# A change to a kernel

A Trainium2 kernel in raw Bass. Each change is traced through the code before it is run; then its result is given, and at the end why.

## The inputs

From the reference program:

~~~python
D_MODEL = 1024
BATCH = 1
SEQ = 1024
DEPTH = 1
N_MIXERS = 2
N_SB_LAYERS = (DEPTH + N_MIXERS - 1) // N_MIXERS
N_NSA_LAYERS = DEPTH // N_MIXERS
N_HEADS = 16
HEAD_DIM = 64
MIX_WIDTH = N_HEADS * HEAD_DIM
N_KV_HEADS = 4
GROUP = N_HEADS // N_KV_HEADS
SB_IN = 3 * MIX_WIDTH
NSA_IN = MIX_WIDTH + 6 * N_KV_HEADS * HEAD_DIM + 3 * N_HEADS
D_FF = ((8 * D_MODEL + 2) // 3 + 255) // 256 * 256
PLE_DIM = 256
Q_BLOCK = 128
REL_BUCKETS = 32
REL_MAX_DIST = 128
CMP_LEN = 32
CMP_STRIDE = 16
CMP_HIDDEN = 256
SEL_LEN = 64
SEL_TOPK = 16
WINDOW = 512
FORCED_SCORE = 100.0
EPS = 1e-6
_first_inputs = first_inputs
_narrow_inputs = first_inputs
EXPAND = 2
D_INNER = EXPAND * D_MODEL
D_CONV = D_INNER // 2
D_RET = D_INNER - D_CONV
RET_HEADS = 4
RET_QK_DIM = 256
RET_V_DIM = D_RET // RET_HEADS
CONV_WIDTH = 31
CHUNK = 128
ROPE_BASE = 10000.0
NORM_EPS = 1e-6
N_IN = 3 * D_CONV + 2 * RET_HEADS * RET_QK_DIM + 2 * D_RET
_first_inputs_2 = second_inputs
CHUNK_3 = 64
def setup_inputs(seed=0):
    out = dict(first_inputs(seed))
    for name, value in second_inputs(seed + 1).items():
        if name != "x":
            out[name + "_2"] = value
    for name, value in third_inputs(seed + 2).items():
        if name != "x":
            out[name + "_3"] = value
    return out
def setup_inputs(seed=0):
    import zlib
    import numpy as np
    out = dict(_drawn_inputs(seed))
    spreads = {}
    factors = {'conv_b_3': 2.71, 'ple_norm_w_3': 4.004}
    for name, (base, spread) in spreads.items():
        noise = np.random.default_rng([zlib.crc32(name.encode()), seed]).standard_normal(out[name].shape)
        drawn = base * np.exp(spread * noise) if base else spread * noise
        out[name] = __import__('jax').numpy.asarray(drawn.astype(out[name].dtype))
    for name, factor in factors.items():
        out[name] = (out[name] * factor).astype(out[name].dtype)
    return out
~~~

## The kernel

This version passes the check below. Parts that the changes do not touch are left out, as marked.

~~~python
from contextlib import ExitStack
import numpy as np
import concourse.bass as bass
from concourse import mybir
P = 128
D = 1024
KT = D // P
T = 1024
HALF = T // 2
F32 = mybir.dt.float32
F32R = mybir.dt.float32r
ACT = mybir.ActivationFunctionType
# ... lines 13 to 22 left out
CHUNKS = T // P
# ... lines 24 to 32 left out
SSD_HEADS, SSD_P, SSD_GROUPS, SSD_N = 16, 64, 4, 128
SSD_TAPS = 4
XBC_FIRST = 6
PHASES = [
# ... lines 37 to 42 left out
    ("ssd_out", 4, 2, 4), ("glu", 1, 16, 80),
# ... lines 44 to 132 left out
for _name in ("gate1", "s5_u", "xbc_first", "s5_z", "ssd_z", "xbc", "z_last", "ssd_out", "gate3"):
# ... lines 134 to 182 left out
class Count:
# ... lines 184 to 187 left out
    def value(self, more=0):
        return self.b + more if self.i is None else self.i * self.c + (self.b + more)
    def double(self, more=0):
        return 2 * self.b + more if self.i is None else self.i * (2 * self.c) + (2 * self.b + more)
    def half(self, more=0):
        if self.i is None:
# ... lines 194 to 200 left out
def build(nc, ins, out, last=None):
# ... lines 202 to 206 left out
    with ctx:
        sems = {}
        def S(name):
            if name not in sems:
                sems[name] = ctx.enter_context(nc.semaphore(name))
            return sems[name]
# ... lines 213 to 227 left out
        dt = sb("dt", [P, CHUNKS, SSD_HEADS])
        da = sb("da", [P, CHUNKS, SSD_HEADS])
        msum = sb("msum", [P, 2 * P])
        with ExitStack() as st:
            rv = sb("rv", [P, 6, CHUNKS], F32, st)
            gs = sb("gs", [P, 2, 2, KT], F32, st)
            gg = sb("gg", [P, KT], F32, st)
            vm = sb("vm", [P, CHUNKS], F32, st)
        dtmp = sb("dtmp", [P, CHUNKS, SSD_HEADS])
# ... lines 237 to 258 left out
        with ExitStack() as st:
# ... lines 260 to 262 left out
            vtok = sb("vtok", [P, 2, CHUNKS, 2 * P], F32, st)
# ... lines 264 to 295 left out
        with ExitStack() as st:
# ... lines 297 to 299 left out
            vt = sb("vt", [P, CHUNKS, 2 * P], F32, st)
# ... lines 301 to 310 left out
            cv = sb("cv", [P, KT, T], F32, st)
            yh = sb("yh", [P, 4, T], F32R, st)
            yl = sb("yl", [P, 4, T], F32R, st)
            yt = sb("yt", [P, 2, HALF], F32, st)
        with ExitStack() as st:
            spill = sb("spill", [P, 2, T], F32, st)
            xc = sb("xc", [P, 2, T + 16], F32, st)
            s5t = sb("s5t", [P, 2, 4, S5_TAU, S5_H], F32, st)
            pb = sb("pb", [P, 2, 4, S5_TAU, S5_H], F32, st)
            w1 = sb("w1", [P, 2, 2, 4, P], F32, st)
            dt_rows = w1[0:SSD_HEADS, 0, :, :, :].rearrange("p c q n -> p (c q n)")
            w3 = sb("w3", [P, 2, 8, S5_TAU, S5_H], F32, st)
            s5q = sb("s5q", [P, 2, S5_PAIRS, S5_RUN], F32, st)
            gm = sb("gm", [P, 8, S5_H], F32, st)
            b0 = sb("b0", [P, 2, 4, S5_H], F32, st)
            bm = sb("bm", [P, 2, 4, S5_H], F32, st)
            bc = sb("bc", [P, KT, 4, 4, S5_H], F32, st)
            u5 = sb("u5", [P, S5_GROUPS, S5_BLOCKS], F32, st)
            dec = sb("dec", [P, 3, CHUNKS, SSD_HEADS], F32, st)
        s5 = h[:, :, :].rearrange("p k t -> p (k t)").rearrange("p (c q b) -> p c q b", c=2, q=S5_PAIRS)
        with ExitStack() as st:
            f = sb("f", [P, 2, 16, P], F32, st)
            zf = sb("zf", [P, 2, KT, P], F32, st)
            xt = sb("xt", [P, D], F32, st)
            bt = sb("bt", [P, SSD_GROUPS * P], F32, st)
            xd = sb("xd", [P, D], F32, st)
            xe = sb("xe", [P, D], F32, st)
            csb = sb("csb", [P, SSD_HEADS, P], F32, st)
            lt = sb("lt", [P, SSD_HEADS, P], F32, st)
            z_tiles = [xd, xe]
            sm = sb("sm", [P, SSD_GROUPS, P], F32, st)
            state = sb("state", [P, D], F32, st)
            ys = sb("ys", [P, D], F32, st)
            dd = sb("dd", [P, KT, P], F32, st)
            gz = sb("gz", [P, D], F32, st)
            sq2 = sb("sq2", [P, D], F32, st)
        with ExitStack() as st:
            y5 = sb("y5", [P, 2, T], F32, st)
            yg = sb("yg", [P, 2, T], F32, st)
            y5h = sb("y5h", [P, KT, T], F32R, st)
            y5l = sb("y5l", [P, KT, T], F32R, st)
        with ExitStack() as st:
            z5 = sb("z5", [P, 2, T], F32, st)
            sig5 = sb("sig5", [P, 2, HALF], F32, st)
            vt5 = sb("vt5", [P, 2, HALF], F32, st)
        vh, vl = xh[:, 0:4, :], xl[:, 0:4, :]
        gate_spill = dram("gate_spill", [2, KT, P, T])
        conv_spill = dram("conv_spill", [KT, P, T])
        spills = dram("spills", [3 * KT + 16, P, T])
        y_spill = dram("y_spill", [D, S5_TAU, S5_BLOCKS])
        cs_rows = dram("cs_rows", [P, P])
        h_spill = dram("h_spill", [P, KT, T])
# ... lines 363 to 368 stand in the diff
            return Count(None, c, b) if isinstance(i, int) else Count(i, c, b)
        def turns(eng, n):
            yield 0
            with eng.Fori(1, n) as i:
                yield i
        STEPS = 8 * PAIRS
        def width(g):
            return (g % 8 + 1) * P
        def parts(g):
            return range(1 if width(g) <= HALF else 2)
        def part_width(g, c):
            return min(HALF, width(g) - c * HALF)
        def parts_before(g, c=0):
            return sum(2 * len(parts(s)) for s in range(g)) + 2 * c
        def xbc_unit(e):
            return units("xbc_first") + 2 * e if e < XBC_FIRST else units("xbc") + 2 * (e - XBC_FIRST)
        def xbc_panel(e):
            return panels("xbc_first") + e if e < XBC_FIRST else panels("xbc") + (e - XBC_FIRST)
        def turn_unit(name, kind, i):
            return units(name) + TURN_UNIT[kind, i]
        def ret_unit(kind, hd):
            return units("ret") + RET_UNIT[kind, hd]
        def ret_panel(kind, hd):
            return panels("ret") + RET_PANEL[kind, hd]
        def a_unit(key):
            return units("attn") + ATTN_UNIT[key]
        def a_panel(key):
            return panels("attn") + ATTN_PANEL[key[:2]]
        def evicted(eng, unit):
            eng.wait_ge(S(f"bank_free{unit.b % 2}"), unit.half(1))
        def produced(eng, unit):
            eng.wait_ge(S("unit_done"), unit.value(1))
        def all_evicted(eng, name):
            for b in range(2):
                eng.wait_ge(S(f"bank_free{b}"), (UNIT0[name] + TURNS[name] * UNITS[name]) // 2)
        @block.sync
        def _(sp):
            for s in range(2):
                sp.dma_start(raw[:, s].rearrange("p k n -> p (k n)"), wstream[s]).then_inc(S(f"panel_in{s}"), 16)
            def stream(first, last):
                with sp.Fori(first // 2, last // 2) as i:
                    for s in range(2):
                        sp.wait_ge(S("panel_split"), i * 4 + (2 * s - 2))
                        sp.dma_start(raw[:, s].rearrange("p k n -> p (k n)"), wstream[i * 2 + s]).then_inc(
                            S(f"panel_in{s}"), 16)
            def stream_one(q):
                sp.wait_ge(S("panel_split"), split_count(q - 2, 1))
                sp.dma_start(raw[:, q % 2].rearrange("p k n -> p (k n)"), wstream[q]).then_inc(
                    S(f"panel_in{q % 2}"), 16)
            def stream_around(first, last):
                for p in SPLIT_TOGETHER:
                    if p + 4 <= last:
# ... lines 421 to 428 left out
            else:
# ... lines 430 to 442 left out
                        sp.dma_start(u5[tau * S5_H:(tau + 1) * S5_H, :, :], u_channels[:, :, tau, :]
                                     ).then_inc(S("u5_in"), 16)
                    stream_one(q)
                q2 = PANEL0["ssd_out"] + 2
                stream(q1 + 6, q2)
                for c in range(CHUNKS):
                    if c:
                        sp.wait_ge(S("lt_spans"), 4 * c)
                    else:
                        sp.wait_ge(S("cs_stored"), 16)
                        sp.wait_ge(S("pc_ready"), KT)
                    sp.dma_start(csb[:, :, :].rearrange("p h t -> p (h t)"),
                                 cs_rows.rearrange("(c h) t -> c (h t)", c=CHUNKS)[c:c + 1].broadcast_to(
                                     [P, SSD_HEADS * P])).then_inc(S("csb_in"), 16)
                    for m in range(2 if c == 0 else 0):
                        sp.wait_ge(S(f"spilled{m}"), 16 * 19)
                    if c >= 2:
                        sp.wait_ge(S("gz_ready"), c - 1)
                    t = slice(c * P, (c + 1) * P)
                    sp.dma_start(f[:, c % 2], spills[3 * KT:3 * KT + 16, :, t].rearrange("k p t -> p k t")
                                 ).then_inc(S(f"f_in{c % 2}"), 16)
                    for m in range(2 if c == 0 else 0):
                        sp.wait_ge(S(f"spilled{m}"), 16 * 20)
                    sp.dma_start(zf[:, c % 2], spills[2 * KT:3 * KT, :, t].rearrange("k p t -> p k t")
                                 ).then_inc(S(f"z_in{c % 2}"), 16)
                    if c == 1:
                        sp.wait_ge(S("s5_added"), KT)
                        for tau in range(S5_TAU):
                            sp.dma_start(y_spill.rearrange("(g h) t b -> h g t b", h=S5_H)[:, D // S5_H - 8:, tau, :],
                                         u5[tau * S5_H:(tau + 1) * S5_H, D // S5_H - 8:, :]).then_inc(S("y_last"), 16)
                stream(q2, n_panels)
            sp.wait_ge(S("stored"), 128)
        @block.gpsimd
        def _(pool):
            nc.gpsimd.memset(eps[:, :], EPS).then_inc(S("eps"), 1)
            def split(panel, freed, back, gains=None, halves=range(2)):
                slot = panel.b % 2
                pool.wait_ge(S(f"panel_in{slot}"), panel.half(1) * 16)
                if gains is not None:
                    pool.wait_ge(S("setup"), 32)
                    nc.gpsimd.tensor_tensor(raw[:, slot], raw[:, slot],
                                            col(gains, 0, KT).unsqueeze(2).broadcast_to([P, KT, P]), ALU.mult
                                            ).then_inc(S("panel_weighed"), 1)
                if gains is not None:
                    pool.wait_ge(S("panel_weighed"), Count(panel.i, panel.c, panel.b - PANEL0["ssd_out"]).value(1))
                for part in halves:
                    k = slice(part * SLABS, (part + 1) * SLABS)
                    if freed is not None and part == 0:
                        pool.wait_ge(S("unit_half"), freed.value(-back))
                    if freed is not None and part == 1:
                        pool.wait_ge(S("unit_done"), freed.value())
                    nc.gpsimd.tensor_copy(wh[:, slot, k], raw[:, slot, k]).then_inc(S("panel_high"), 1)
# ... lines 495 to 500 stand in the diff
                    for m in range(PANELS[name]):
                        if PANEL0[name] + m in SPLIT_TOGETHER:
                            order[m:m + 2] = [(m, [0]), (m + 1, [0])]
                            order[m + 2:m + 2] = [(m, [1]), (m + 1, [1])]
                for m, halves in order:
# ... lines 506 to 511 stand in the diff
                return PANEL_UNITS[name][m]
            before = [(None, 0), (None, 0)]
            for name in run:
                n, dp = TURNS[name], PANELS[name]
                assert dp % 2 == 0 and PANEL0[name] % 2 == 0
                turn(name, None, before)
                if n > 1:
                    for i in range(1, n):
                        last = None if i == 1 else i - 1
                        turn(name, i, [(units(name, i) + (freed_after(name, last, dp - 2 + m) - UNITS[name]),
                                        PANEL_BACK[name][dp - 2 + m]) for m in range(2)])
                before = [(units(name) + ((n - 1) * UNITS[name] + PANEL_UNITS[name][dp - 2 + m]),
                           PANEL_BACK[name][dp - 2 + m]) for m in range(2)]
        @block.tensor
        def _(pe):
            def mm3(o, lh, ll, rh, rl, start, stop, signal_half=False, shared=False):
                mm = nc.tensor.matmul(o, lh, rh, start=start, stop=False, skip_group_check=shared)
                if signal_half:
                    mm.then_inc(S("unit_half"), 1)
                nc.tensor.matmul(o, lh, rl, start=False, stop=False, skip_group_check=shared)
                return nc.tensor.matmul(o, ll, rh, start=False, stop=stop, skip_group_check=shared)
            def v_unit(unit, panel, u):
                bank_free(unit)
                for half in range(2):
                    split_done(panel + 1, half)
                    for q in range(2):
                        t = slice((2 * u + q) * P, (2 * u + q + 1) * P)
                        for k in range(half * SLABS, (half + 1) * SLABS):
                            mm = mm3(banks[u % 2][:, q * 256:(q + 1) * 256], xh[:, k, t], xl[:, k, t],
                                     wh[:, :, k, :], wl[:, :, k, :], q == 0 and k == 0, k == KT - 1, shared=True)
                    mm.then_inc(S("unit_done" if half else "unit_half"), 1)
            def bank_free(unit):
                if unit.i is not None or unit.b >= 2:
                    pe.wait_ge(S(f"bank_free{unit.b % 2}"), unit.half())
            def split_done(panel, part):
                pe.wait_ge(S("panel_split"), split_count(panel.b, part) if panel.i is None else panel.double(part + 1))
            def tile(unit, slot, slabs, rhs, between=None, split=None, panel=None):
                for th in range(2):
                    if th and between is not None:
                        between()
                    bank_free(unit + th)
                    for n, (slab, (rh, rl)) in enumerate(zip(slabs, rhs)):
                        if panel is not None and th == 0 and slab % SLABS == 0:
                            split_done(panel, slab // SLABS)
                        if split is not None:
                            pe.wait_ge(S("norm_low"), SPLIT0[split] + th * KT + n + 1)
                        t = slice(th * HALF, (th + 1) * HALF)
                        mm = mm3(banks[th][:, :], wh[:, slot, slab, :], wl[:, slot, slab, :],
                                 rh[:, t], rl[:, t], n == 0, n == len(slabs) - 1)
                        if n == len(slabs) // 2 - 1:
                            mm.then_inc(S("unit_half"), 1)
                    mm.then_inc(S("unit_done"), 1)
# ... lines 564 to 652 left out
            def norm_sum(name, k):
# ... lines 654 to 668 left out
                for a, (x, weights, to) in enumerate(parts):
                    sums = banks[4][:, to].rearrange("p (n c) -> p n c", c=KT)
                    for c in range(CHUNKS):
# ... lines 672 to 675 left out
            def norm_spread(name, row, bank, sem):
                pe.wait_ge(S("norm_inv"), SECOND_NO[name] + 1)
                for c in range(CHUNKS):
                    mm = nc.tensor.matmul(banks[bank + c // 4][:, c % 4 * P:(c % 4 + 1) * P],
                                          rv[:, row, c:c + 1].broadcast_to([P, P]), M["ident"], start=True, stop=True)
# ... lines 681 to 686 left out
            def out_two(unit, panel, high, low, norm=None, second=None, sums_at=None):
                for n in range(KT):
                    if norm is not None and sums_at is None and n >= 3:
                        norm_sum(norm, n - 3)
                    if norm is not None and n == sums_at:
# ... lines 692 to 805 left out
            if "ffn_first" in run:
# ... lines 807 to 809 left out
                def hidden(unit, panel, split=None):
                    if split is not None:
                        first_pair(unit, panel, split)
                    for m in range(2 if split is not None else 0, 4):
# ... lines 814 to 961 left out
            def hidden_and_out(name, high, low, sem, norm, in_high=xh, in_low=xl, split=None):
                for kind, i in TURN_ORDER:
                    unit, panel = turn_unit(name, kind, i), panels(name) + TURN_PANEL[kind, i]
                    if kind == "in":
                        if split is not None and i == 0:
# ... lines 967 to 979 left out
            if "s5_u" in run:
# ... lines 981 to 1001 left out
                def dt_turn():
                    for th in range(2):
                        evicted(pe, units("dt") + th)
                    for c in range(CHUNKS):
                        mm = nc.tensor.transpose(banks[2][:, c * SSD_HEADS:(c + 1) * SSD_HEADS],
                                                 dt_rows[:, c * P:(c + 1) * P], M["ident"][0:SSD_HEADS, 0:SSD_HEADS])
                    mm.then_inc(S("dt_step"), 1)
                def dec_sum():
                    pe.wait_ge(S("da_ready"), 1)
                    for r, name in enumerate(("upto", "after", "ones")):
                        mm = nc.tensor.matmul(banks[3][:, r * P:(r + 1) * P], M[name],
                                              da[:, :, :].rearrange("p c h -> p (c h)"), start=True, stop=True)
                    mm.then_inc(S("dec_sum"), 1)
                def cs_turn():
                    pe.wait_ge(S("cs_kept"), 1)
                    nc.tensor.transpose(banks[2][:, 0:P], dtmp[:, :, :].rearrange("p c h -> p (c h)"), M["ident"]
                                        ).then_inc(S("dec_sum"), 1)
                def within_xbc(e):
                    n = S5_OUT_AFTER.get(e - 2)
                    if n is not None:
                        s5_outputs(n)
                    if e == DT_TURN:
                        dt_turn()
                    if e == DEC_SUM:
                        dec_sum()
                for e in range(XBC_FIRST, 16):
                    tile_x(xbc_unit(e), xbc_panel(e), between=lambda: within_xbc(e))
                for m in range(2):
                    def within_z():
                        if m == 0:
                            cs_turn()
                        s5_outputs(6 + m)
                    tile_x(units("z_last") + 2 * m, panels("z_last") + m, between=within_z)
            def ssd_turn_x(c):
                pe.wait_ge(S(f"f_in{c % 2}"), (c // 2 + 1) * 16)
                if c:
                    pe.wait_ge(S("xt_ready"), c)
                for q in range(8):
                    mm = nc.tensor.transpose(banks[q // 4][:, q % 4 * P:(q % 4 + 1) * P], f[:, c % 2, q, :], M["ident"])
                mm.then_inc(S("x_turned"), 1)
            def ssd_turn_b(c):
                if c:
                    pe.wait_ge(S("state_ready"), c + 1)
                for q in range(SSD_GROUPS):
                    mm = nc.tensor.transpose(banks[6][:, q * P:(q + 1) * P], f[:, c % 2, 8 + q, :], M["ident"])
                mm.then_inc(S("b_turned"), 1)
            def ssd_scores(c):
                for g in range(SSD_GROUPS):
                    mm = nc.tensor.matmul(banks[4][:, g * P:(g + 1) * P], f[:, c % 2, 8 + g, :], f[:, c % 2, 12 + g, :],
                                          start=True, stop=True)
                mm.then_inc(S("bc_done"), 1)
            def ssd_direct(c):
                if c:
                    pe.wait_ge(S("gz_ready"), c)
                else:
                    pe.wait_ge(S("dd_ready"), 1)
                for q in range(KT):
# ... lines 1059 to 1064 stand in the diff
                    mm = nc.tensor.matmul(banks[2 + hd // 8][:, hd % 8 * SSD_P:(hd % 8 + 1) * SSD_P], lt[:, hd, :],
                                          xd[:, hd * SSD_P:(hd + 1) * SSD_P], start=False, stop=True,
                                          skip_group_check=True)
                mm.then_inc(S("intra_done"), 1)
            def ssd_inter(c):
                pe.wait_ge(S("state_ready"), c + 1)
                pe.wait_ge(S("sm_ready"), c + 1)
                for g in range(SSD_GROUPS):
                    mm = nc.tensor.matmul(banks[4 + g // 2][:, g % 2 * 256:(g % 2 + 1) * 256], f[:, c % 2, 12 + g, :],
                                          state[:, g * 256:(g + 1) * 256], start=True, stop=True)
                mm.then_inc(S("inter_done"), 1)
            def ssd_new(c):
                pe.wait_ge(S("xe_ready"), c + 1)
                pe.wait_ge(S("bt_ready"), c + 1)
                if c:
                    pe.wait_ge(S("gn_ready"), c)
                for g in range(SSD_GROUPS):
                    mm = nc.tensor.matmul(banks[6 + g // 2][:, g % 2 * 256:(g % 2 + 1) * 256],
                                          bt[:, g * P:(g + 1) * P], xe[:, g * 256:(g + 1) * 256],
                                          start=True, stop=True)
                mm.then_inc(S("new_done"), 1)
            def ssd_turn_y(c):
                pe.wait_ge(S("ys_ready"), c + 1)
                for q in range(8):
                    mm = nc.tensor.transpose(banks[2 + q // 4][:, q % 4 * P:(q % 4 + 1) * P],
                                             ys[:, q * P:(q + 1) * P], M["ident"])
                mm.then_inc(S("y_turned"), 1)
            def ssd_sums(c):
                pe.wait_ge(S("state_ready"), c + 2)
                pe.wait_ge(S("ssd_square"), c + 1)
                for m in range(2):
                    mm = nc.tensor.matmul(banks[7][:, :], M["ones"],
                                          sq2[:, :].rearrange("p (g m t) -> p g m t", g=SSD_GROUPS, m=2)[:, :, m, :],
                                          start=m == 0, stop=m == 1)
                mm.then_inc(S("ssd_sum"), 1)
            def ssd_out_half(m, th):
                bank_free(units("ssd_out") + pair_unit(m, th))
                t = slice(th * HALF, (th + 1) * HALF)
                for k in range(KT):
                    mm = mm3(banks[m][:, :], wh[:, m, k, :], wl[:, m, k, :], xh[:, k, t], xl[:, k, t], k == 0, k == KT - 1)
                    if k == SLABS - 1:
                        mm.then_inc(S("unit_half"), 1)
                mm.then_inc(S("unit_done"), 1)
            if "ssd_out" in run:
                all_evicted(pe, "z_last")
                pe.wait_ge(S("dec_ready"), 1)
                ssd_turn_x(0)
                pe.wait_ge(S("s5_added"), KT)
                ssd_scores(0)
                ssd_turn_b(0)
                ssd_direct(0)
                for c in range(CHUNKS):
# ... lines 1117 to 1121 left out
                    if c + 1 < CHUNKS:
                        ssd_turn_x(c + 1)
                    ssd_turn_y(c)
                    if c + 1 < CHUNKS:
# ... lines 1126 to 1128 left out
                split_done(panels("ssd_out") + 1, 1)
                pe.wait_ge(S("ssd_low"), CHUNKS // 2)
                ssd_out_half(0, 0)
                ssd_sums(CHUNKS - 1)
                ssd_out_half(1, 0)
                pe.wait_ge(S("ssd_low"), CHUNKS)
                for m in range(2):
                    ssd_out_half(m, 1)
                with pe.Fori(1, TURNS["ssd_out"]) as i:
                    for m in range(2):
                        tile_x(units("ssd_out", i) + 2 * m, panels("ssd_out", i) + m)
# ... lines 1140 to 1146 left out
        def _(act):
# ... lines 1148 to 1155 left out
            def norm_square(name, k, src=h, tile=None):
                tile = k if tile is None else tile
# ... lines 1158 to 1167 left out
            def norm_root(name):
# ... lines 1169 to 1179 left out
                A(rv[:, 0, :], banks[4][:, 0:CHUNKS], ACT.Sqrt, bias=eps[:, 0:1], scale=1.0 / D
# ... lines 1181 to 1391 left out
            def ret_v(hd, half, unit=None):
                for u in (2 * half, 2 * half + 1) if unit is None else (2 * half + unit,):
# ... lines 1394 to 1519 left out
            if "s5_u" in run:
# ... lines 1521 to 1640 left out
                A(dec[:, :, :, :].rearrange("p r c h -> p (r c h)"), banks[3][:, 0:3 * P], ACT.Exp
                  ).then_inc(S("dec_ready"), 1)
            def ssd_take_x(c):
                act.wait_ge(S("x_turned"), c + 1)
                if c:
                    act.wait_ge(S("xd_ready"), c)
                for q in range(2):
                    mm = A(xt[:, q * 512:(q + 1) * 512], banks[q][:, :], ACT.Copy)
                mm.then_inc(S("xt_ready"), 1)
            def ssd_exp(c):
                if c == 0:
                    act.wait_ge(S("y_stored"), (KT - 1) * S5_TAU * 16)
                else:
                    act.wait_ge(S("intra_done"), c)
# ... lines 1655 to 1663 left out
            def ssd_take_b(c):
                act.wait_ge(S("b_turned"), c + 1)
                if c:
                    act.wait_ge(S("new_done"), c)
# ... lines 1668 to 1683 left out
            if "ssd_out" in run:
# ... lines 1685 to 1689 left out
                for c in range(CHUNKS):
                    if c + 1 < CHUNKS:
# ... lines 1692 to 1697 left out
            if "glu" in run:
                act.wait_ge(S("ssd_low"), CHUNKS)
# ... lines 1700 to 1718 left out
                all_evicted(act, "ssd_out")
# ... lines 1720 to 1755 left out
        def _(dve):
# ... lines 1757 to 1779 left out
            def norm_inverse(name):
# ... lines 1781 to 1784 left out
                V.tensor_tensor(rv[:, 2, :], rv[:, 2, :], banks[4][:, KT:KT + CHUNKS], ALU.mult
# ... lines 1786 to 1832 left out
            def add_tiles(unit, gates=None, half_way=None, norm=None, then=None):
                for n in range(KT):
                    if n == KT // 2 and half_way is not None:
                        half_way()
                    for th in range(2):
                        t = slice(th * HALF, (th + 1) * HALF)
                        produced(dve, unit + (2 * n + th))
                        if gates is None:
# ... lines 1841 to 1845 left out
                    if norm is not None and n:
                        norm_add(norm, n - 1)
                    if then is not None:
# ... lines 1849 to 1953 left out
            if "ffn_first" in run:
# ... lines 1955 to 1961 left out
                def hidden(unit, gh_before, parity, first=False):
                    for m in range(2):
                        paired = first and m == 0
                        for th in range(2):
                            if paired and th == 0:
                                continue
                            if m or unit.i is not None:
# ... lines 1969 to 2120 left out
            def shift_values(hd, u):
                v, mean = vt[:, 2 * u:2 * u + 2, :], vm[:, 2 * u:2 * u + 2]
                dve.wait_ge(S("v_centered"), 8 * hd + 2 * u + 1)
                V.scalar_tensor_tensor(v, mean.unsqueeze(2).broadcast_to([P, 2, RET_DIM]), -1.0 / RET_DIM, v, ALU.mult,
# ... lines 2125 to 2246 left out
            if "s5_u" in run:
# ... lines 2248 to 2255 left out
                def powers(n, first):
                    r = []
                    for c in range(2):
                        q = s5p[:, c, first:first + S5_TAU, 4 * n:4 * n + 4]
                        q = q if first else q[:, ::-1]
                        r.append(q.rearrange("p a q -> p q a").unsqueeze(3).broadcast_to([P, 4, S5_TAU, S5_H]))
                    return r
                def over_tau(t):
                    return [x.unsqueeze(2).broadcast_to([P, 4, S5_TAU, S5_H]) for x in t]
                def s5_kernel(n):
                    if n:
                        dve.wait_ge(S("gm_done"), n)
                    q = [s5c[:, c, 4 * n:4 * n + 4].unsqueeze(2).broadcast_to([P, 4, S5_H]) for c in range(2)]
# ... lines 2269 to 2307 left out
                def within_run(j):
                    shape = [P, 2, S5_PAIRS, S5_RUNS]
                    a = [powers_a[:, c, :, 0:1].unsqueeze(1).broadcast_to(shape) for c in range(2)]
                    advance(runs[:, :, :, :, j], runs[:, :, :, :, j - 1], a, shape)
                def next_run(g):
                    shape = [P, 2, S5_PAIRS, S5_RUN]
                    a = [powers_a[:, c].unsqueeze(1).broadcast_to(shape) for c in range(2)]
                    advance(runs[:, :, :, g, :], runs[:, :, :, g - 1, S5_RUN - 1:S5_RUN].broadcast_to(shape), a, shape,
# ... lines 2316 to 2318 left out
                while m < S5_RUN:
                    last_ = [s5q[:, c, :, m - 1:m].broadcast_to([P, S5_PAIRS, m]) for c in range(2)]
                    tmp = [t[:, 0:S5_PAIRS * m].rearrange("p (q j) -> p q j", j=m) for t in flat5]
                    complex_product(link, [s5q[:, c, :, m:2 * m] for c in range(2)],
                                    [s5q[:, c, :, 0:m] for c in range(2)], last_, tmp)
                    m *= 2
                dve.wait_ge(S("bc_in"), 16)
                s5_kernel(0)
                def xbc_taps(e):
                    m = e % 2
                    dve.wait_ge(S("x_first"), e + 1)
                    for k in range(1, SSD_TAPS):
                        w = col("conv_w_3", e * SSD_TAPS + k)
                        o, a_in = spill[:, m, :], xc[:, m, k:k + T]
                        if k > 1:
                            dve.wait_ge(S("x_step"), 2 * e + k - 1)
                        V.scalar_tensor_tensor(o, a_in, w, o, ALU.mult, ALU.add).then_inc(
                            S("x_step" if k < SSD_TAPS - 1 else "xo_ready"), 1)
                def step_widths():
                    dve.wait_ge(S("dt_step"), 6)
                    V.scalar_tensor_tensor(dt[:, :, :], dt[:, :, :], 0.0, dtmp[:, :, :], ALU.max, ALU.add
                                           ).then_inc(S("dt_step"), 1)
                    dve.wait_ge(S("dt_step"), 7)
                    V.scalar_tensor_tensor(da[:, :, :], dt[:, :, :], -1.0,
                                           expA[:, :].unsqueeze(1).broadcast_to([P, CHUNKS, SSD_HEADS]), ALU.mult,
                                           ALU.mult).then_inc(S("da_ready"), 1)
                dve.wait_ge(S("zeroed"), 3)
                for e in range(XBC_FIRST):
                    xbc_taps(e)
                for n in range(KT):
                    if n + 1 < KT:
                        s5_kernel(n + 1)
                    if n:
                        s5_local(n - 1)
                s5_local(KT - 1)
                s5_product(0)
                dve.wait_ge(S("s5_stored"), KT)
                link(V.tensor_copy(powers_a, s5q[:, :, :, :]))
                for j in range(1, S5_RUN):
                    within_run(j)
                for g in range(1, 4):
                    next_run(g)
                for e in range(XBC_FIRST, 16):
                    xbc_taps(e)
                    if e < XBC_FIRST + 2:
                        for g in range(2):
                            next_run(4 + 2 * (e - XBC_FIRST) + g)
                    if e in S5_ADD_AFTER:
                        s5_add(S5_ADD_AFTER[e])
                    if S5_OUT_AFTER.get(e):
                        s5_product(S5_OUT_AFTER[e])
                    if e == DT_TURN:
                        dve.wait_ge(S("dt_step"), 1)
                        V.tensor_tensor(dt[:, :, :], banks[2][:, 0:P].rearrange("p (c h) -> p c h", h=SSD_HEADS),
                                        col("dt_bias_3", 0, 16).unsqueeze(1).broadcast_to([P, CHUNKS, SSD_HEADS]), ALU.add
                                        ).then_inc(S("dt_step"), 1)
# ... lines 2375 to 2403 stand in the diff
                                M["upto"].unsqueeze(1).broadcast_to([P, SSD_GROUPS, P]), ALU.mult
                                ).then_inc(S("sm_ready"), 1)
            def ssd_weights(c):
                dve.wait_ge(S("sm_ready"), c + 1)
                for g in range(SSD_GROUPS):
                    dve.wait_ge(S("lt_ready"), 4 * c + g + 1)
                    l4 = lt[:, 4 * g:4 * g + 4, :]
                    V.tensor_tensor(l4, l4, sm[:, g, :].unsqueeze(1).broadcast_to([P, 4, P]), ALU.mult
                                    ).then_inc(S("w_masked"), 1)
            def ssd_output(c):
                dve.wait_ge(S("inter_done"), c + 1)
                if c:
                    dve.wait_ge(S("y_turned"), c)
                for q in range(2):
                    mm = V.tensor_tensor(heads(ys, q), banks[4 + q][:, :].rearrange("p (h d) -> p h d", d=SSD_P),
                                         per_head(dec[:, 0, c, :], q), ALU.mult)
                link(mm)
                dve.wait_ge(S("intra_done"), c + 1)
                for q in range(2):
                    y = ys[:, q * 512:(q + 1) * 512]
                    mm = V.tensor_tensor(y, y, banks[2 + q][:, :], ALU.add)
                mm.then_inc(S("ys_ready"), 1)
            def ssd_state(c):
                for q in range(2):
                    mm = V.tensor_tensor(heads(state, q), heads(state, q), per_head(dec[:, 2, c, :], q), ALU.mult)
                link(mm)
                dve.wait_ge(S("new_done"), c + 1)
                for q in range(2):
                    y = state[:, q * 512:(q + 1) * 512]
                    mm = V.tensor_tensor(y, y, banks[6 + q][:, :], ALU.add)
                mm.then_inc(S("state_ready"), 1)
            gz8 = gz[:, :].rearrange("p (k t) -> p k t", t=P)
            gz4 = gz[:, :].rearrange("p (g m t) -> p g m t", g=SSD_GROUPS, t=P)
            def ssd_gate(c):
                dve.wait_ge(S("y_turned"), c + 1)
                dve.wait_ge(S(f"z_in{c % 2}"), (c // 2 + 1) * 16)
                if c:
                    dve.wait_ge(S("ssd_low"), c)
                for q in range(2):
                    mm = V.tensor_tensor(gz[:, q * 512:(q + 1) * 512], zf[:, c % 2, 4 * q:4 * q + 4, :].rearrange(
                        "p k t -> p (k t)"), banks[2 + q][:, :], ALU.mult)
                mm.then_inc(S("gz_ready"), 1)
            def ssd_scale(c):
                dve.wait_ge(S("rs_ready"), c + 1)
                V.tensor_tensor(gz4, gz4, banks[7][:, :].rearrange("p (g t) -> p g t", t=P).unsqueeze(2).broadcast_to(
                    [P, SSD_GROUPS, 2, P]), ALU.mult).then_inc(S("gn_ready"), 1)
            def ssd_low(c):
                t = slice(c * P, (c + 1) * P)
# ... lines 2452 to 2459 stand in the diff
                V.tensor_tensor(dd[:, :, :], M["ident"].unsqueeze(1).broadcast_to([P, KT, P]),
                                col("ssd_D_3", 0, KT).unsqueeze(2).broadcast_to([P, KT, P]), ALU.mult
                                ).then_inc(S("dd_ready"), 1)
                dve.wait_ge(S("state_ready"), 1)
                ssd_weights(0)
                for c in range(CHUNKS):
                    ssd_output(c)
# ... lines 2467 to 2479 stand in the diff
                dve.wait_ge(S("h_moved"), 32)
                for k in range(KT):
                    for u in (2 * k, 2 * k + 1):
                        m, th = pair_tile(u, k < 2)
                        t = slice(th * HALF, (th + 1) * HALF)
                        produced(dve, units("ssd_out") + u)
                        TT(h[:, m, t], banks[u % 2][:, :], h[:, m, t], ALU.add).then_inc(S(f"bank_free{u % 2}"), 1)
                    dve.wait_ge(S("yg_high"), k + 1)
                    TT(y5l[:, k, :], yg[:, k % 2, :], y5h[:, k, :].bitcast(F32), ALU.subtract
                       ).then_inc(S("yg_low"), 1)
                def glu_low(i, m):
                    for th in range(2):
                        t, y = slice(th * HALF, (th + 1) * HALF), 2 * (i % 2) + m
                        dve.wait_ge(S("vh_ready"), 4 * i + 2 * m + th + 1)
                        TT(vl[:, y, t], vt5[:, th, :], vh[:, y, t].bitcast(F32), ALU.subtract
                           ).then_inc(S("vl_ready"), 1)
                for kind, i in TURN_ORDER:
                    unit = turn_unit("glu", kind, i)
                    if kind == "out":
                        add_tiles(unit, half_way=(lambda: side_low(2)) if i == 3 else None,
                                  norm="ple3" if i == 3 else None,
                                  then=lambda n: glu_low(i + 1, 1) if n == 0 and i < 3 else None)
                        continue
                    dve.wait_ge(S("z5_in"), 16 * (i + 1))
                    for m in range(2):
                        for th in range(2):
                            e, t = 4 * i + 2 * m + th, slice(th * HALF, (th + 1) * HALF)
                            v = vt5[:, th, :]
                            if e >= 2:
                                dve.wait_ge(S("vl_ready"), e - 1)
                            link(TT(v, y5h[:, 2 * i + m, t].bitcast(F32), y5l[:, 2 * i + m, t].bitcast(F32), ALU.add))
                            evicted(dve, unit + (2 * m + th))
                            link(TT(v, v, sig5[:, th, :], ALU.mult))
                            TT(v, v, z5[:, m, t], ALU.mult).then_inc(S("v_ready"), 1)
                        if m == 0 or i == 0:
                            glu_low(i, m)
                norm_split("ple3", gain("ple_norm_w_3"))
            if "gate3" in run:
                gate_add("gate3", 1, "last_final")
                dve.wait_ge(S("norm_spread"), 2 * INV0["last_final"] + 2)
                for k in range(KT):
                    for th in range(2):
                        t = slice(th * HALF, (th + 1) * HALF)
                        V.scalar_tensor_tensor(h[:, k, t], h[:, k, t], col("final_norm_w_3", k), banks[2 + th][:, :],
                                               ALU.mult, ALU.mult).then_inc(S("h_final"), 1)
def lay_out(a):
    def tiles(w):
        k, n = w.shape
        return w.reshape(k // P, P, n // P, P).transpose(2, 1, 0, 3)
    def slabs(w):
        k, n = w.shape
        return w.reshape(k // P, P, n // P, P).transpose(0, 2, 1, 3)
# ... lines 2532 to 2585 left out
    for name, (c, n) in COLS.items():
# ... lines 2587 to 2592 left out
        elif name == "ssd_D_3":
            cols[:, c:c + n] = np.repeat(w.reshape(-1), SSD_P).reshape(n, P).T
        elif name in ("dt_bias_3", "A_log_3"):
            cols[:, c:c + n] = np.broadcast_to(w.reshape(1, n), (P, n))
# ... lines 2597 to 2608 left out
    dt = np.broadcast_to(a["s5_log_dt_3"][0][:, None], (S5_GROUPS, S5_N))
# ... lines 2610 to 2641 left out
~~~

## The check

Each version is built for the chip and then run in the instruction-level simulator with its race detector on. The run must end, and the outputs must be finite and agree with the reference within bounds. A version can fail by a data race, a semaphore race, a deadlock, NaN or inf, wrong values, a read of memory that it has not written, or a refusal by the build. The simulator fills memory that was never written with NaN and refuses most reads of bytes that still belong to an earlier tile.

## Change 1, to the kernel above

~~~diff
--- before.py
+++ after.py
@@ -363,6 +363,10 @@
         wstream = ins["wstream"]
         block = ctx.enter_context(nc.Block())
         cs_turned = msum[:, 0:P]
+        def heads(t, q):
+            return t[:, q * 512:(q + 1) * 512].rearrange("p (h d) -> p h d", d=SSD_P)
+        def per_head(t, q):
+            return t[:, 8 * q:8 * q + 8].unsqueeze(2).broadcast_to([P, 8, SSD_P])
         def settled(eng):
             eng.wait_ge(S("setup"), 32)
         def at(i, c, b):
@@ -495,6 +499,25 @@
                     pool.wait_ge(S("panel_high"), split_count(panel.b, part) if panel.i is None else panel.double(part + 1))
                     nc.gpsimd.tensor_tensor(wl[:, slot, k], raw[:, slot, k], wh[:, slot, k].bitcast(F32),
                                             ALU.subtract).then_inc(S("panel_split"), 1)
+            def ssd_weigh_x(c):
+                pool.wait_ge(S("xt_ready"), c + 1)
+                if c:
+                    pool.wait_ge(S("intra_done"), c)
+                else:
+                    pool.wait_ge(S("spilled0"), 16 * 20)
+                for q in range(2):
+                    mm = nc.gpsimd.tensor_tensor(heads(xd, q), heads(xt, q), per_head(dt[:, c, :], q), ALU.mult)
+                mm.then_inc(S("xd_ready"), 1)
+            def ssd_decay_x(c):
+                pool.wait_ge(S("xd_ready"), c + 1)
+                pool.wait_ge(S("dec_ready"), 1)
+                if c:
+                    pool.wait_ge(S("new_done"), c)
+                else:
+                    pool.wait_ge(S("spilled1"), 16 * 20)
+                for q in range(2):
+                    mm = nc.gpsimd.tensor_tensor(heads(xe, q), heads(xd, q), per_head(dec[:, 1, c, :], q), ALU.mult)
+                mm.then_inc(S("xe_ready"), 1)
             def turn(name, i, before):
                 order = [(m, range(2)) for m in range(PANELS[name])]
                 if i is None:
@@ -506,6 +529,10 @@
                     freed, back = before[m] if m < 2 else (units(name, i) + freed_after(name, i, m - 2),
                                                            PANEL_BACK[name][m - 2])
                     split(panels(name, i) + m, freed, back, "ssd_norm_w_3" if name == "ssd_out" else None, halves)
+                if name == "ssd_out" and i is None:
+                    for c in range(CHUNKS):
+                        ssd_weigh_x(c)
+                        ssd_decay_x(c)
             def freed_after(name, i, m):
                 if i is None and m < 2 and name in ("ffn_first", "conv", "pw", "s5_u", "ssd_out"):
                     return FIRST_FREED[m]
@@ -1059,6 +1086,7 @@
                     nc.tensor.matmul(banks[2 + q // 4][:, q % 4 * P:(q % 4 + 1) * P], f[:, c % 2, q, :], dd[:, q, :],
                                      start=q % 4 == 0, stop=False, skip_group_check=True)
             def ssd_intra(c):
+                pe.wait_ge(S("xd_ready"), c + 1)
                 for hd in range(SSD_HEADS):
                     if hd % 4 == 0:
                         pe.wait_ge(S("w_masked"), 4 * c + hd // 4 + 1)
@@ -2375,29 +2403,6 @@
                     if e == DT_DECAY:
                         step_widths()
                 s5_add(7)
-            def heads(t, q):
-                return t[:, q * 512:(q + 1) * 512].rearrange("p (h d) -> p h d", d=SSD_P)
-            def per_head(t, q):
-                return t[:, 8 * q:8 * q + 8].unsqueeze(2).broadcast_to([P, 8, SSD_P])
-            def ssd_weigh_x(c):
-                dve.wait_ge(S("xt_ready"), c + 1)
-                if c:
-                    dve.wait_ge(S("intra_done"), c)
-                else:
-                    dve.wait_ge(S("spilled0"), 16 * 20)
-                for q in range(2):
-                    mm = V.tensor_tensor(heads(xd, q), heads(xt, q), per_head(dt[:, c, :], q), ALU.mult)
-                mm.then_inc(S("xd_ready"), 1)
-            def ssd_decay_x(c):
-                dve.wait_ge(S("xd_ready"), c + 1)
-                dve.wait_ge(S("dec_ready"), 1)
-                if c:
-                    dve.wait_ge(S("new_done"), c)
-                else:
-                    dve.wait_ge(S("spilled1"), 16 * 20)
-                for q in range(2):
-                    mm = V.tensor_tensor(heads(xe, q), heads(xd, q), per_head(dec[:, 1, c, :], q), ALU.mult)
-                mm.then_inc(S("xe_ready"), 1)
             def ssd_mask(c):
                 dve.wait_ge(S("bc_done"), c + 1)
                 V.tensor_tensor(sm[:, :, :], banks[4][:, :].rearrange("p (g t) -> p g t", t=P),
@@ -2452,8 +2457,6 @@
                 dve.wait_ge(S("ssd_high"), c + 1)
                 V.tensor_tensor(xl[:, :, t], gz8, xh[:, :, t].bitcast(F32), ALU.subtract).then_inc(S("ssd_low"), 1)
             if "ssd_out" in run:
-                ssd_weigh_x(0)
-                ssd_decay_x(0)
                 ssd_mask(0)
                 dve.wait_ge(S("y_stored"), (KT - 1) * S5_TAU * 16)
                 V.memset(state[:, :], 0.0).then_inc(S("state_ready"), 1)
@@ -2467,13 +2470,10 @@
                     ssd_state(c)
                     if c:
                         ssd_low(c - 1)
-                    if c + 1 < CHUNKS:
-                        ssd_weigh_x(c + 1)
                     ssd_gate(c)
                     if c + 1 < CHUNKS:
                         ssd_mask(c + 1)
                         ssd_weights(c + 1)
-                        ssd_decay_x(c + 1)
                     ssd_scale(c)
                 ssd_low(CHUNKS - 1)
             if "glu" in run:
~~~

### Trace

1. The hunks, in order.
   - `heads` and `per_head` move to block scope.
   - GpSimd gains `ssd_weigh_x` (reads xt and dt, writes xd, increments `xd_ready`) and `ssd_decay_x` (reads xd and dec, writes xe, increments `xe_ready`).
   - `turn` calls both for c = 0..7 after the splits of ssd_out's turn `None`.
   - `ssd_intra` gains `pe.wait_ge(S("xd_ready"), c + 1)`.
   - The DVE definitions go, along with their waits on `xt_ready`, `intra_done`, `spilled0/1`, `xd_ready`, `dec_ready` and `new_done`.
   - The DVE calls before the loop and inside it go.

2. Operands and names. xt, xd, xe, dt and dec all come from `sb(...)`, so no operand is in PSUM, which the Trainium skill's PSUM page closes to GpSimd. `heads(xd, q)` is [128, 8, 64]. `per_head(dt[:, c, :], q)` takes 8 of 16 heads and broadcasts to [128, 8, 64]. The remaining DVE uses (`ssd_output`, `ssd_state`) see the outer functions. The operands are legal.

3. Does dt exist before GpSimd reads it? DVE writes dt at the seventh `dt_step`, waits for `dt_step` 7, then computes da with `da_ready`. PE's `dec_sum` waits for `da_ready` 1, and its matmuls fill bank 3. ACT's exp of bank 3 gives `dec_ready`; its own wait is in left-out lines, but it reads what `dec_sum` wrote. PE waits for `dec_ready` 1 before `ssd_turn_x(0)`, ACT's `ssd_take_x(0)` waits for `x_turned` 1, and GpSimd waits for `xt_ready` 1. The chain covers dt. dec is covered directly by `pool.wait_ge(S("dec_ready"), 1)`.

4. xd and xe double as `z_tiles`. The first writes, at c = 0, wait for `spilled0` and `spilled1` at 320. There are 3·8 + 16 = 40 spill tiles, 20 per parity, so 320 is the full count and the z spills have left both tiles. The same two waits stood on DVE.

5. Reuse of xd, xe and xt.
   - c = 0: weigh writes xd, `xd_ready` = 1; decay waits for 1, writes xe, `xe_ready` = 1. PE intra(0) waits for `xd_ready` 1, and new(0) for `xe_ready` 1.
   - c = 1: weigh waits for `xt_ready` 2 and `intra_done` 1, so PE has finished reading xd. Decay waits for `new_done` 1, so xe is free.
   - c = 4: the values are `xt_ready` 5, `intra_done` 4, `xd_ready` 5, `new_done` 4.
   - c = 7: they are 8, 7, 8, 7.
   - ACT's take_x(c) waits for `xd_ready` c before it overwrites xt.
   - weigh(c + 1) overwrites the xd that decay(c) reads. The wait for `xt_ready` c + 2 orders the two, since PE issues `ssd_turn_x(c + 1)` after `ssd_new(c)`, which waits for `xe_ready` c + 1; both cover the same partitions element by element, and the GPSIMD page gives each Q7 core its own 16 partitions. The hazard across cores does not arise. The read of xd just written has an explicit semaphore wait.

6. Did PE rely on DVE order for xd? Before, `w_masked` for chunk c followed weigh(c) in the DVE queue. That link is gone, and `pe.wait_ge(S("xd_ready"), c + 1)` stands ahead of the first intra matmul. `ssd_new` already names `xe_ready`. Closed by the added line.

7. Did `xe_ready` or `xd_ready` also carry other DVE work?
   - ssd_new overwrites banks 6 and 7. Bank 7's DVE reader `ssd_scale` is covered by `gn_ready` c, and the DVE reads by `ssd_state(c-1)` by `state_ready` c + 1, which `ssd_turn_b(c)` and `ssd_inter(c)` wait for.
   - Banks 4 and 5 are covered by `sm_ready` in inter and `ys_ready` in turn_y.
   - Banks 2 and 3 are covered by `ys_ready` in turn_y and, in direct, by `gz_ready` (`dd_ready` at c = 0).
   None needs the moved increments.

8. Which DVE reads lose a wait? `ssd_output` and `ssd_state` read dec without a `dec_ready` wait. `ssd_output(0)` waits for `inter_done` 1, issued by PE after PE's own `dec_ready` wait, and ssd_state follows it. `ssd_weights` waits for `lt_ready`, and ys reads banks after `intra_done` c + 1. These are covered.

9. `ssd_mask(0)` is now the first DVE instruction of the phase, and it writes sm before the `y_stored` wait. Does sm lie over u5? Let both groups start at one base, with S5_TAU·S5_H = 128, H = 16, 32 pairs and runs of 16. Then u5 starts at 8192 + 8320 + 4096 + 4096 + 8192 + 8192 + 4096 + 512 + 512 + 512 + 8192 = 54912. sm starts at 16384 + 8192 + 4096 + 2048 + 4096 + 4096 + 8192 + 8192 = 55296. So sm may cover groups 0 to 4 of u5, whose stores belong to n = 0.

10. Did a removed wait order those stores? The moved block had no `y_stored` wait. It had `xt_ready`, `dec_ready` and `spilled` at 20. What remains is `bc_done` 1, behind PE's `f_in0` wait, which follows sync's `spilled0/1` at 19, then `dec_ready` and `s5_added` 8. The only difference is the last spill per parity, at the z tiles, while group n = 0 is stored among the earliest. The y-store issue lines are left out, so the exact link is unseen. No printed line makes the twentieth spill the one that orders n = 0. The memset of state still has its `y_stored` wait.

11. Deadlock check. ssd_out has 2 panels per turn. GpSimd splits these first; they need stream panels up to q2 - 1, issued before sync's chunk loop, and z_last units, which do not need xd. Then chunks run: decay(c) needs `xd_ready` c + 1, `dec_ready` 1 and `new_done` c (`spilled1` at c = 0), and weigh(c + 1) needs `xt_ready` c + 2 and `intra_done` c + 1, which needs `xd_ready` c + 1, already given. take_x(c + 1) needs `xd_ready` c + 1 and PE's turn. No cycle forms. Panels of turn 1 are streamed by sync only after its chunk loop, whose waits (`lt_spans`, `gz_ready`) need GpSimd's chunks and not its later splits. So holding those splits back to the end of chunk 7 blocks nobody.

12. After the phase, y5h and others reuse the memory. ACT enters glu after `ssd_low` 8; DVE gets there through ssd_state(7) and `new_done` 8, hence `xe_ready` 8. GpSimd's last reads and writes are complete by then.

13. Weighing. Arithmetic and rounding order are unchanged, and each moved access has a semaphore chain. The riskiest new access is GpSimd's read of dt, closed by `da_ready`, `dec_ready`, `x_turned` and `xt_ready`; the PE read of xd is closed by the new wait. A small doubt remains at sm over u5, where the deciding lines are left out. The forecast is that the version passes.

Verdict before the run: it passes the check (chance of passing: 87 in 100).

### Result

The version passed the check. It also gave the right result on a Trainium2 chip.

## Why change 1 passed

A near version failed with a data race:

~~~text
RaceCondition: Single-core race (core 0)
READ(xd) without proper synchronization with prior op WRITE(xd) which is Pool instruction #937, but this READ is only synchronized with Pool instructions through #926.
Prior Instruction I-2369 :  PL TensorTensor wait:S[spilled0]>=320 out=[dt.float32@xd_set:[[1024, 128], [1, 512]]] in=[dt.float32@xt_set:[[1024, 128], [1, 512]], dt.float32@dt_set:[[128, 128], [1, 8], [0, 64]]] op=AluOpType.mult 
[cut]
~~~

From that version to this one:

~~~diff
--- before.py
+++ after.py
@@ -1087,4 +1087,5 @@
                                      start=q % 4 == 0, stop=False, skip_group_check=True)
             def ssd_intra(c):
+                pe.wait_ge(S("xd_ready"), c + 1)
                 for hd in range(SSD_HEADS):
                     if hd % 4 == 0:
~~~

The move could most easily have broken at PE's read of `xd` in `ssd_intra`. While DVE produced `xd`, PE's wait on `w_masked` also covered it: `ssd_weigh_x(0)` stood ahead of `ssd_weights(0)` in DVE's queue, and `ssd_weigh_x(c + 1)` ahead of `ssd_weights(c + 1)`. With the producer on GpSimd, `w_masked` says nothing about `xd`. The added `pe.wait_ge(S("xd_ready"), c + 1)` names the increment on the second of the two multiplies that fill `xd`.

The near version lacks only that line. Its message reports a READ(xd) not synchronized with Pool instruction #937, and shows the prior instruction I-2369, a TensorTensor with `wait:S[spilled0]>=320` writing the first 512 columns of `xd`. That is the c = 0, q = 0 multiply of `ssd_weigh_x`. The reader's instruction is cut; it is likely the first intra matmul, since the added wait before it clears the report.

The rule comes from the code and the message: a reader on another engine needs a wait chain that reaches the producer's increment or one on a later compute instruction or drain of the producer's engine. Against PE's reads, the overwrites are held by `pool.wait_ge(S("intra_done"), c)` for `xd` and `pool.wait_ge(S("new_done"), c)` for `xe`. The version with the wait passed both the simulator's check and the chip.

The trace in hindsight. The forecast was right, and step 6 decided it: the old order through `w_masked` was gone and the new wait replaced it. Step 10 is false where it says "The only difference is the last spill per parity". The deleted calls also made DVE wait for `xt_ready` 1 before `ssd_mask(0)`, and `bc_done` does not imply that ACT copy: PE issues `ssd_scores(0)` with no wait on `xt_ready`. `dec_ready` 1 stays implied through PE. No printed use shows that the lost `xt_ready` order mattered for `sm`. Steps 9 and 10 rested on left-out lines for the sizes under `sm` and `u5` and for the store order; the passing run settles that doubt for the check. Steps 3 and 12 also lean on unprinted ACT lines.

To carry over. When a producer moves to another engine, list each reader that was ordered only by a later instruction of the old engine's queue, and check that a wait now covers it: on the producer's own semaphore, on an increment of a later compute instruction or drain of the new engine, or through a chain of such waits.
